# A change to a kernel

A Trainium2 kernel in Tile. Each change is traced through the code before it is run; then its result is given, and at the end why.

## The inputs

From the reference program:

~~~python
D_MODEL = 1024
BATCH = 1
SEQ = 256
DEPTH = 2
N_MIXERS = 2
PLE_DIM = 256
FFN_HIDDEN = ((8 * D_MODEL // 3 + 255) // 256) * 256
DA_HEADS = 8
DA_HEAD_DIM = D_MODEL // (2 * DA_HEADS)
Q_BLOCK = 128
NA_HEADS = 16
NA_HEAD_DIM = D_MODEL // NA_HEADS
GRID_W = 64
NA_KR = 8
NA_KC = 16
NORM_EPS = 1e-6
SUBLN_EPS = 1e-5
N_HEADS = 16
HEAD_DIM = D_MODEL // N_HEADS
HD = N_HEADS * HEAD_DIM
D_FF = ((8 * D_MODEL + 3 * 256 - 1) // (3 * 256)) * 256
BLOCK_Q = 128
N_A = DEPTH // 2
N_B = DEPTH - N_A
EPS = 1e-6
_drawn_inputs = setup_inputs
def setup_inputs(seed=0):
    out = dict(first_inputs(seed))
    for name, value in second_inputs(seed + 1).items():
        if name != "x":
            out[name + "_2"] = value
    return out
def setup_inputs(seed=0):
    import zlib
    import numpy as np
    out = dict(_drawn_inputs(seed))
    spreads = {}
    factors = {'norm_ple': 5.791,
     'da_lambda_k1': 8.0,
     'da_lambda_q2': 8.0,
     'na_b_qkv': 3.836,
     'attn_norm_g_2': 2.789,
     'shared_norm_g_2': 3.397,
     'shared_b_f_2': 5.372,
     'shared_k_norm_g_2': 8.0,
     'fox_q_norm_g_2': 8.0,
     'ple_norm_g_2': 8.0}
    for name, (base, spread) in spreads.items():
        noise = np.random.default_rng([zlib.crc32(name.encode()), seed]).standard_normal(out[name].shape)
        drawn = base * np.exp(spread * noise) if base else spread * noise
        out[name] = __import__('jax').numpy.asarray(drawn.astype(out[name].dtype))
    for name, factor in factors.items():
        out[name] = (out[name] * factor).astype(out[name].dtype)
    return out
~~~

## The kernel

This version passes the check below. Parts that the changes do not touch are left out, as marked.

~~~python
import math
from contextlib import ExitStack
import concourse.bass as bass
import concourse.tile as tile
from concourse import mybir
from concourse.masks import make_identity
from concourse._compat import with_exitstack
F32 = mybir.dt.float32
F32R = mybir.dt.float32r
AF = mybir.ActivationFunctionType
ALU = mybir.AluOpType
AX = mybir.AxisListType
P = 128
S = 256
D = 1024
F = 2816
DC = D // P
CG = 512
NH = 16
EPS = 1e-6
SUBLN_EPS = 1e-5
BIG = 3.4e38
NEG = -1e30
LAM_INIT = 0.8 - 0.6 * math.exp(-0.3 * 0)
G_MIX, G_FFN, G_PLE, G_FIN = (0, 8), (16, 24), (32, 40), 48
G_ATT2, G_SH, G_FFN2, G_PLE2 = (56, 64), 72, (80, 88), (96, 104)
G_SUB, G_BNA = 112, 113
NG = G_BNA + 24
class Weights:
    def __init__(self, nc, raw, wh, wl, specs, ahead):
        self.nc, self.raw, self.wh, self.wl = nc, raw, wh, wl
        self.specs, self.ahead = specs, ahead
        self.ready, self.i, self.n = [], 0, 0
    def _fetch(self):
        nc = self.nc
        nk, ncol, parts = self.specs[self.n]
# ... lines 37 to 43 left out
        c0 = 0
# ... lines 45 to 59 left out
    def take(self, n=1):
        while self.n < len(self.specs) and self.n < self.i + n + self.ahead:
            self._fetch()
        got = self.ready[self.i : self.i + n]
        self.ready[self.i : self.i + n] = [None] * n
        self.i += n
        return got
@with_exitstack
def two_blocks_kernel(ctx: ExitStack, tc: tile.TileContext, a: dict, out: bass.AP):
    nc = tc.nc
    PS = bass.MemoryType.PSUM
# ... lines 71 to 82 stand in the diff
    psb = pool("psb", 4, space=PS)
    specs = []
    def add(ap, cols, k0=0, k1=None):
        k1 = ap.shape[0] if k1 is None else k1
        for k in range(k0, k1, 4 * P):
            e = min(k1, k + 4 * P)
            specs.append(((e - k) // P, cols[1] - cols[0], [ap[k:e, cols[0] : cols[1]]]))
    def add_pair(ap0, c0, ap1, c1, w):
        for k in (0, 4 * P):
            specs.append(
                (4, 2 * w, [ap0[k : k + 4 * P, c0 : c0 + w], ap1[k : k + 4 * P, c1 : c1 + w]])
            )
    g512 = lambda i: (i * CG, i * CG + CG)
# ... lines 96 to 105 stand in the diff
        add_pair(gw, g0 + 5 * CG, uw, u0 + 5 * CG, 256)
        for cg in range(2):
            add(down, g512(cg))
        for cg in range(2):
            add(pgate, g512(cg))
    def tail_specs(l):
        if l < 2:
            wo = a["da_w_o"][0] if l == 0 else a["na_w_o"][0]
            add_tail(wo, a["ple_w_proj"][l], (a["ffn_w_gate"][l], 0), (a["ffn_w_up"][l], 0),
                     a["ffn_w_down"][l], a["ple_w_gate"][l])
        else:
            i = l - 2
            wo = a["sb_w_o_2"][0] if i == 0 else a["fox_w_o_2"][0]
# ... lines 119 to 150 stand in the diff
        c = cst.tile([P, n], F32, tag=tag, name=tag)
        nc.gpsimd.memset(c, fill)
        return c
    def select(ap, n, base, cm, step, fill):
        nc.gpsimd.affine_select(
            out=ap, in_=ap, pattern=[[step, n]], compare_op=ALU.is_ge, fill=fill, base=base,
            channel_multiplier=cm,
        )
# ... lines 159 to 161 left out
    nc.scalar.activation(nd, nd, AF.Abs)
    nc.vector.tensor_scalar(nd, nd, -1.0, None, op0=ALU.mult)
    ndist = [nd[:, P:384], nd[:, 0:S]]
    wmask = const("wmask", 64, 0.0)
    for r in range(2):
# ... lines 167 to 183 stand in the diff
    lsum = cst.tile([P, 2], F32, tag="lsum", name="lsum")
    for m in range(2):
        nc.vector.tensor_tensor(out=junk[:, 0:64], in0=lrow[:, 2 * m], in1=lrow[:, 2 * m + 1],
                                op=ALU.mult)
        nc.vector.tensor_reduce(out=lsum[:, m : m + 1], in_=junk[:, 0:64], axis=AX.X, op=ALU.add)
    nc.scalar.activation(lsum, lsum, AF.Exp)
    nlam = cst.tile([P, 1], F32, tag="nlam", name="nlam")
    nc.vector.tensor_tensor(out=nlam, in0=lsum[:, 1:2], in1=lsum[:, 0:1], op=ALU.subtract)
    nc.vector.tensor_scalar(nlam, nlam, -LAM_INIT, None, op0=ALU.add)
    sub8 = cst.tile([P, 1], F32, tag="sub8", name="sub8")
    nc.vector.tensor_scalar(sub8, gc[:, G_SUB : G_SUB + 1], 1.0 - LAM_INIT, None, op0=ALU.mult)
    bq8 = cst.tile([P, 8], F32, tag="bq8", name="bq8")
# ... lines 196 to 209 left out
    def nm(s):
        cnt[0] += 1
        return f"{s}_{cnt[0]}"
    utile = lambda shape, dt=F32: up.tile(shape, dt, tag="u", name=nm("u"))
    stile = lambda shape, dt=F32: st.tile(shape, dt, tag="st", name=nm("st"))
    bank = lambda: psb.tile([P, 512], F32, tag="psb", name=nm("b"))
    mbank = lambda: mmp.tile([P, 512], F32, tag="mm", name=nm("mm"))
    small = lambda n=1: sm.tile([P, 8], F32, tag="sm", name=nm("sm"))[:, 0:n]
    def split_out(hi, lo, src, scale=None, bias=None):
        if bias is not None:
            nc.scalar.activation(hi, src, AF.Identity, bias=bias)
            nc.vector.scalar_tensor_tensor(out=lo, in0=src, scalar=bias, in1=hi.bitcast(F32),
                                           op0=ALU.add, op1=ALU.subtract)
        elif scale is not None:
            nc.scalar.activation(hi, src, AF.Copy, scale=scale)
            nc.vector.scalar_tensor_tensor(out=lo, in0=src, scalar=scale, in1=hi.bitcast(F32),
                                           op0=ALU.mult, op1=ALU.subtract)
        else:
            nc.scalar.activation(hi, src, AF.Copy)
            nc.vector.tensor_tensor(out=lo, in0=src, in1=hi.bitcast(F32), op=ALU.subtract)
    def power(v, n=1):
        nc.gpsimd.tensor_tensor(out=v, in0=v, in1=mhalf[:, 0:n], op=ALU.pow)
    def norm_x(gains):
        res = [[] for _ in gains]
        for t in range(2):
            xs = [(utile([P, DC, P], F32R), utile([P, DC, P], F32R)) for _ in gains]
            for c4 in range(0, DC, 4):
                b = bank()
                for c in range(c4, c4 + 4):
                    nc.tensor.transpose(b[:, (c - c4) * P : (c - c4 + 1) * P],
                                        h[t][:, c * P : (c + 1) * P], ident)
                for c in range(c4, c4 + 4):
                    for (hi, lo), g in zip(xs, gains):
                        split_out(hi[:, c], lo[:, c], b[:, (c - c4) * P : (c - c4 + 1) * P],
                                  scale=g[:, c : c + 1])
            for r, x in zip(res, xs):
# ... lines 246 to 256 stand in the diff
            xh, xl = x[0][:, k], x[1][:, k]
            nc.tensor.matmul(ps, xh, w[1][:, k], start=first and k == 0, stop=False)
            nc.tensor.matmul(ps, xh, w[0][:, k], start=False, stop=False)
            nc.tensor.matmul(ps, xl, w[0][:, k], start=False, stop=last and k == n - 1)
    def chunks(x, k0, n, t=None):
# ... lines 262 to 297 stand in the diff
    for hd in range(NH):
        nc.gpsimd.dma_start(out=rt[7 * hd : 7 * hd + 7, :], in_=a["na_rpb"][0, hd, 4:11, :])
    nc.gpsimd.tensor_copy(rr_[0:112], rt[0:112].unsqueeze(1).to_broadcast([112, 32, RC]))
    rep = drp.tile([112, 64 * RC], F32, tag="rep", name="rep")
# ... lines 302 to 382 stand in the diff
                src = bass.AP(tensor=rep.tensor, offset=rep.offset + row * n + 15,
                              ap=[[RC - 1, 64], [n, 6], [1, 64]])
                nc.gpsimd.dma_start(out=b[64 * r2 : 64 * r2 + 64, j], in_=src)
# ... lines 386 to 492 stand in the diff
            else:
# ... lines 494 to 500 stand in the diff
                    nc.tensor.transpose(b[0:66, (2 * j + t) * P : (2 * j + t + 1) * P],
                                        gas[t][:, h2 + j], ident)
            dst = res[h2 // 4][0:66, h2 % 4 : h2 % 4 + 2].rearrange("p h s -> p (h s)")
# ... lines 504 to 539 stand in the diff
        for t in range(2):
            ps = mbank()[:, 0:NH]
            mm3(ps, x[t], w, True, True)
            f = cst.tile([P, NH], F32, tag=f"f{t}", name=f"f{t}")
            nc.vector.scalar_tensor_tensor(out=f, in0=ps, scalar=rs[t], in1=bfrow, op0=ALU.mult,
# ... lines 545 to 552 left out
        for t in range(2):
            ps = mbank()[:, 0:NH]
            nc.tensor.matmul(ps, tri_le, ls[t], start=True, stop=t == 0)
            if t == 1:
                nc.tensor.matmul(ps, ones, ls[0], start=False, stop=True)
            f = cst.tile([P, NH], F32, tag=f"fc{t}", name=f"fc{t}")
            nc.vector.tensor_copy(f, ps)
# ... lines 560 to 568 stand in the diff
        w = W.take(1)[0]
        pj = [utile([P, D]) for _ in range(2)]
        for t in range(2):
            for cg in range(2):
                ps = mbank()
                mm3(ps, chunks(x, 0, 2, t), tuple(y[:, :, cg * CG : (cg + 1) * CG] for y in w),
                    True, True)
                nc.scalar.activation(pj[t][:, cg * CG : (cg + 1) * CG], ps, AF.Copy)
        return pj
# ... lines 578 to 586 stand in the diff
            if grp < 5:
                pg = project(x)
                pu = project(x)
                n = CG
            else:
# ... lines 592 to 595 left out
            for t in range(2):
                sg = stile([P, CG])[:, 0:n]
                nc.scalar.activation(sg, pg[t], AF.Silu, scale=rs[t])
                nc.vector.scalar_tensor_tensor(out=sg, in0=pu[t], scalar=rs[t], in1=sg,
                                               op0=ALU.mult, op1=ALU.mult)
                b = bank()
                for c in range(n // P):
                    nc.tensor.transpose(b[:, c * P : (c + 1) * P], sg[:, c * P : (c + 1) * P],
                                        ident)
# ... lines 605 to 610 stand in the diff
                w = W.take(1)[0]
                for t in range(2):
                    mm3(ps[t], chunks(aTs[i], 0, 4, t), w, i == 0, False)
            ws = W.take(3)
            for t in range(2):
# ... lines 616 to 619 left out
    def ple(g, pj, last):
        (x,) = norm_x([g])
        rs = [rstd_of(t) for t in range(2)]
        for cg in range(2):
            for t, ps in enumerate(project(x)):
# ... lines 625 to 628 left out
                add_h(t, cg, s)
                if last:
                    nc.sync.dma_start(out=out[0, t * P : (t + 1) * P, cg * CG : (cg + 1) * CG],
                                      in_=h[t][:, cg * CG : (cg + 1) * CG])
    gcol = lambda i: gc[:, i : i + 8]
# ... lines 634 to 646 stand in the diff
        elif l == 3:
            x, xs = norm_x([gcol(G_ATT2[1]), gcol(G_SH)])
            rs = [rstd_of(t) for t in range(2)]
# ... lines 650 to 691 stand in the diff
    "ffn_w_up", "ffn_w_down", "ple_w_proj", "ple_w_gate", "sb_w_qkv_2", "sb_w_o_2",
    "shared_w_kvf_2", "shared_b_f_2", "fox_w_q_2", "fox_w_o_2", "ffn_w_gu_2", "ffn_w_d_2",
    "ple_w_gate_2", "ple_w_proj_2",
]
_ROWS = ["norm_final", "shared_b_f_2"]
# ... lines 697 to 725 left out
~~~

## The check

Each version is built for the chip and then run in the instruction-level simulator with its race detector on. The run must end, and the outputs must be finite and agree with the reference within bounds. A version can fail by a data race, a semaphore race, a deadlock, NaN or inf, wrong values, a read of memory that it has not written, or a refusal by the build. The simulator fills memory that was never written with NaN and refuses most reads of bytes that still belong to an earlier tile. Tile gives a tile its slot at its first write; tiles of one tag take their slots in the order in which the code first writes them, while other ready work may be reordered; a deadlock over slots is found when the kernel is built.

## Change 1, to the kernel above

~~~diff
--- before.py
+++ after.py
@@ -71,12 +71,13 @@
     pool = lambda name, bufs, **kw: ctx.enter_context(tc.tile_pool(name=name, bufs=bufs, **kw))
     cst = pool("cst", 1)
     raw, whp, wlp = pool("raw", 3), pool("wh", 4), pool("wl", 4)
-    up = pool("u", 18)
-    st = pool("st", 4)
-    ep = pool("e", 3)
+    up = pool("u", 17)
+    pxp = pool("px", 1)
+    st = pool("st", 6)
+    ep = pool("e", 4)
     atp = pool("at", 2)
     bp = pool("bias", 2)
-    sm = pool("sm", 16)
+    sm = pool("sm", 24)
     rp = pool("rp", 4)
     drp = pool("drp", 1, space=bass.MemoryType.DRAM)
     mmp = pool("mmp", 4, space=PS)
@@ -96,10 +97,10 @@
     def add_tail(wo, proj, gate, up_, down, pgate):
         gw, g0 = gate
         uw, u0 = up_
-        specs.append((2, D, [proj]))
         for half in range(2):
             for cg in range(2):
                 add(wo, g512(cg), half * 4 * P, half * 4 * P + 4 * P)
+        specs.append((2, D, [proj]))
         for g in range(5):
             add(gw, (g0 + g * CG, g0 + g * CG + CG))
             add(uw, (u0 + g * CG, u0 + g * CG + CG))
@@ -119,32 +120,38 @@
             gu = a["ffn_w_gu_2"][i]
             add_tail(wo, a["ple_w_proj_2"][i], (gu, 0), (gu, F), a["ffn_w_d_2"][i],
                      a["ple_w_gate_2"][i])
+    def add256(ap, c):
+        specs.append((8, 256, [ap[:, c : c + 256]]))
     for l in range(4):
         if l < 3:
             w = (a["da_w_qkv"], a["na_w_qkv"], a["sb_w_qkv_2"])[l][0]
-            for g in (4, 5, 0, 2, 1, 3):
+            for g in (0, 2, 4, 5):
                 add(w, g512(g))
+            for c in (512, 768):
+                add256(w, c)
+                add256(w, D + c)
         else:
-            w = a["shared_w_kvf_2"]
-            for g in (2, 3):
-                add(w, g512(g))
+            w, wq = a["shared_w_kvf_2"], a["fox_w_q_2"][0]
             specs.append((8, NH, [w[:, 2 * D : 2 * D + NH]]))
-            for g in (0, 1):
-                add(w, g512(g))
-            for g in (0, 1):
-                add(a["fox_w_q_2"][0], g512(g))
+            add(w, g512(0))
+            add(wq, g512(0))
+            add(w, g512(2))
+            add(w, g512(3))
+            for c in (512, 768):
+                add256(w, c)
+                add256(wq, c)
         tail_specs(l)
+    ident = cst.tile([P, P], F32, tag="ident", name="ident")
+    make_identity(nc, ident)
     h = []
     for t in range(2):
         ht = cst.tile([P, D], F32, tag=f"h{t}", name=f"h{t}")
         nc.scalar.dma_start(out=ht, in_=a["x"][0, t * P : (t + 1) * P, :])
         h.append(ht)
     gc = cst.tile([P, NG], F32, tag="gc", name="gc")
-    nc.gpsimd.dma_start(out=gc, in_=a["gains"])
+    nc.sync.dma_start(out=gc, in_=a["gains"])
     W = Weights(nc, raw, whp, wlp, specs, 2)
     W.take(0)
-    ident = cst.tile([P, P], F32, tag="ident", name="ident")
-    make_identity(nc, ident)
     mhalf = cst.tile([P, 8], F32, tag="mhalf", name="mhalf")
     nc.gpsimd.memset(mhalf, -0.5)
     def const(tag, n, fill):
@@ -167,17 +174,14 @@
         m = wmask[64 * r : 64 * r + 64]
         select(m[:, 0:48], 48, 8, -1, 1, NEG)
         select(m[:, 16:64], 48, 7 - 16, 1, -1, NEG)
-    smask = const("smask", 384, 0.0)
-    select(smask[:, 0:128], 128, -1, -1, 1, NEG)
-    select(smask[:, 256:384], 128, -1, -1, 1, NEG)
+    smask = const("smask", P, 0.0)
+    select(smask, P, -1, 1, -1, NEG)
     cmask = const("cmask", 256, 0.0)
     select(cmask[:, 128:256], 128, 0, 1, -1, NEG)
     ones = const("ones", P, 1.0)
-    tri_ge = const("tri_ge", P, 1.0)
-    select(tri_ge, P, 0, 1, -1, 0.0)
     tri_le = const("tri_le", P, 1.0)
     select(tri_le, P, 0, -1, 1, 0.0)
-    junk = cst.tile([P, D], F32, tag="junk", name="junk")
+    junk = cst.tile([P, CG], F32, tag="junk", name="junk")
     lrow = cst.tile([P, 4, 64], F32, tag="lrow", name="lrow")
     nc.gpsimd.dma_start(out=lrow.rearrange("p a b -> p (a b)"),
                         in_=a["lam"].to_broadcast([P, 256]))
@@ -246,11 +250,15 @@
                 r.append(x)
         return res
     def rstd_of(t):
-        r = rp.tile([P, 1], F32, tag="rs", name=nm("rs"))
-        nc.scalar.activation(junk, h[t], AF.Square, accum_out=r)
-        nc.gpsimd.tensor_scalar(r, r, 1.0 / D, EPS, op0=ALU.mult, op1=ALU.add)
-        power(r)
-        return r
+        r = rp.tile([P, 2], F32, tag="rs", name=nm("rs"))
+        for cg in range(2):
+            nc.scalar.activation(junk, h[t][:, cg * CG : (cg + 1) * CG], AF.Square,
+                                 accum_out=r[:, cg : cg + 1])
+        r0 = r[:, 0:1]
+        nc.gpsimd.tensor_tensor(out=r0, in0=r0, in1=r[:, 1:2], op=ALU.add)
+        nc.gpsimd.tensor_scalar(r0, r0, 1.0 / D, EPS, op0=ALU.mult, op1=ALU.add)
+        power(r0)
+        return r0
     def mm3(ps, x, w, first, last):
         n = w[0].shape[1]
         for k in range(n):
@@ -262,36 +270,44 @@
         if t is None:
             return tuple(y[:, k0 : k0 + n] for y in x)
         return tuple(y[:, k0 : k0 + n, t * P : (t + 1) * P] for y in x)
-    def project(x, ncol=CG):
+    def project(x):
         w = W.take(2)
         res = []
         for t in range(2):
             ps = mbank()
             for k in range(2):
-                mm3(ps[:, 0:ncol], chunks(x[t], 4 * k, 4), w[k], k == 0, k == 1)
+                mm3(ps, chunks(x[t], 4 * k, 4), w[k], k == 0, k == 1)
             res.append(ps)
         return res
+    def project256(x):
+        w = W.take(1)[0]
+        res = []
+        for t in range(2):
+            ps = mbank()[:, 0:256]
+            mm3(ps, x[t], w, True, True)
+            res.append(ps)
+        return res
+    def project_n(x, n):
+        return project(x) if n == 4 else project256(x)
     def keep_v(x, rs):
         v = [utile([P, D]) for _ in range(2)]
         for g in range(2):
             for t, ps in enumerate(project(x)):
                 nc.scalar.activation(v[t][:, g * CG : (g + 1) * CG], ps, AF.Copy, scale=rs[t])
         return v
-    def keep_t(x, rs, evac):
-        r = utile([P, 4, S])
+    def keep_t(x, rs, r, c0, n, evac):
         stg = []
-        for t, ps in enumerate(project(x)):
+        for t, ps in enumerate(project_n(x, n)):
             s = stile([P, CG])
-            nc.scalar.activation(s, ps, AF.Copy, scale=rs[t])
+            nc.scalar.activation(s[:, 0 : n * P], ps, AF.Copy, scale=rs[t])
             stg.append(s)
-        for c2 in range(0, 4, 2):
+        for c2 in range(0, n, 2):
             b = bank()
             for c in range(2):
                 for t in range(2):
                     nc.tensor.transpose(b[:, (2 * c + t) * P : (2 * c + t + 1) * P],
                                         stg[t][:, (c2 + c) * P : (c2 + c + 1) * P], ident)
-            evac(r, b, c2)
-        return r
+            evac(r[:, c2 : c2 + 2], b, c0 + c2)
     RC = 31
     rr_ = utile([P, 32, RC])
     rt = cst.tile([P, RC], F32, tag="rpb", name="rpb")
@@ -302,81 +318,10 @@
     for i in range(2):
         nc.gpsimd.dma_start(out=rep[:, i * 32 * RC : (i + 1) * 32 * RC],
                             in_=rr_[0:112].rearrange("p a b -> p (a b)"))
-    def evac_copy(scale):
-        def f(r, b, c2):
-            nc.scalar.activation(r[:, c2 : c2 + 2].rearrange("p c s -> p (c s)"), b, AF.Copy,
-                                 scale=scale)
-        return f
-    def evac_each(scale=None, bias=None):
-        def f(r, b, c2):
-            for c in range(2):
-                src = b[:, c * S : (c + 1) * S]
-                if bias is None:
-                    nc.scalar.activation(r[:, c2 + c], src, AF.Copy, scale=scale(c2 + c))
-                else:
-                    nc.scalar.activation(r[:, c2 + c], src, AF.Identity, scale=scale,
-                                         bias=bias(c2 + c))
-        return f
-    def diff_heads(grp, qT, kT, v):
-        oT = (utile([P, 4, S], F32R), utile([P, 4, S], F32R))
-        for c in range(4):
-            hd = grp * 4 + c
-            slope = 2.0 ** (-(hd + 1))
-            bt = bank()
-            aT = atp.tile([P, 2, S], F32, tag="at", name=nm("at"))
-            btv = bt.rearrange("p (k q) -> p k q", k=2)
-            rrs = []
-            bs = [bank(), bank()]
-            for t in range(2):
-                for m in range(2):
-                    r0 = 64 * m
-                    nc.tensor.matmul(bs[m][:, t * S : (t + 1) * S],
-                                     qT[r0 : r0 + 64, c, t * P : (t + 1) * P],
-                                     kT[r0 : r0 + 64, c, :], start=True, stop=True)
-            for t in range(2):
-                e = ep.tile([P, 2, S], F32, tag="e", name=nm("e"))
-                mn, ss = small(2), small(2)
-                for m in range(2):
-                    nc.vector.tensor_tensor_reduce(
-                        out=e[:, m], in0=bs[m][:, t * S : (t + 1) * S], in1=ndist[t],
-                        scale=-slope, scalar=BIG, op0=ALU.add, op1=ALU.min,
-                        accum_out=mn[:, m : m + 1])
-                    nc.scalar.activation(e[:, m], e[:, m], AF.Exp, bias=mn[:, m : m + 1],
-                                         scale=-1.0, accum_out=ss[:, m : m + 1])
-                rr, cf = small(2), small()
-                nc.vector.reciprocal(rr, ss)
-                nc.vector.scalar_tensor_tensor(out=cf, in0=ss[:, 0:1], scalar=nlam,
-                                               in1=rr[:, 1:2], op0=ALU.mult, op1=ALU.mult)
-                nc.vector.scalar_tensor_tensor(out=e[:, 0], in0=e[:, 1], scalar=cf, in1=e[:, 0],
-                                               op0=ALU.mult, op1=ALU.add)
-                for k in range(2):
-                    nc.tensor.transpose(btv[:, k, t * P : (t + 1) * P],
-                                        e[:, 0, k * P : (k + 1) * P], ident)
-                nc.vector.tensor_copy(aT[:, :, t * P : (t + 1) * P],
-                                      btv[:, :, t * P : (t + 1) * P])
-                rrs.append(rr)
-            bo = bank()
-            on = stile([P, 2, P])
-            for t in range(2):
-                o = bo[:, t * P : (t + 1) * P]
-                for k in range(2):
-                    nc.tensor.matmul(o, aT[:, k, t * P : (t + 1) * P],
-                                     v[k][:, hd * P : (hd + 1) * P], start=k == 0, stop=k == 1)
-                r0 = rrs[t][:, 0:1]
-                f = small()
-                nc.scalar.activation(junk[:, 0:P], o, AF.Square, scale=r0, accum_out=f)
-                nc.gpsimd.tensor_scalar(f, f, 1.0 / P, SUBLN_EPS, op0=ALU.mult, op1=ALU.add)
-                power(f)
-                nc.gpsimd.tensor_tensor(out=f, in0=f, in1=r0, op=ALU.mult)
-                nc.scalar.activation(on[:, t], o, AF.Copy, scale=f)
-            bx = bank()
-            for t in range(2):
-                nc.tensor.transpose(bx[:, t * P : (t + 1) * P], on[:, t], ident)
-            split_out(oT[0][:, c], oT[1][:, c], bx[:, 0:S], scale=sub8)
-        return oT
-    def na_bias(hp):
+    nb_dram = drp.tile([8, P, 768], F32, tag="nb", name="nb_dram")
+    def na_bias_prepare(hp):
+        n = 64 * RC
         b = bp.tile([P, 2, 6, 64], F32, tag="bias", name=nm("nb"))
-        n = 64 * RC
         for r2 in range(2):
             for j in range(2):
                 row = (2 * hp + j) * 7 + 1 - r2
@@ -386,107 +331,167 @@
         bm = b.rearrange("p j e c -> p (j e) c")
         nc.vector.tensor_tensor(out=bm, in0=bm, in1=wmask.unsqueeze(1).to_broadcast([P, 12, 64]),
                                 op=ALU.add)
-        return b.rearrange("p j e c -> p j (e c)")
-    def softmax_rows(b, bias, e):
-        mn, ss = small(), small()
-        nc.vector.tensor_tensor_reduce(out=e, in0=b, in1=bias, scale=-1.0, scalar=BIG, op0=ALU.add,
-                                       op1=ALU.min, accum_out=mn)
+        nc.gpsimd.dma_start(out=nb_dram[hp], in_=b.rearrange("p j e c -> p (j e c)"))
+    def evac_copy(scale):
+        def f(r, b, c0):
+            nc.scalar.activation(r.rearrange("p c s -> p (c s)"), b, AF.Copy, scale=scale)
+        return f
+    def evac_each(scale, bias=None):
+        def f(r, b, c0):
+            for c in range(2):
+                src = b[:, c * S : (c + 1) * S]
+                if bias is None:
+                    nc.scalar.activation(r[:, c], src, AF.Copy, scale=scale(c0 + c))
+                else:
+                    i = bias[1] + c0 + c
+                    nc.scalar.activation(r[:, c], src, AF.Identity, scale=scale,
+                                         bias=bias[0][:, i : i + 1])
+        return f
+    etile = lambda: ep.tile([P, 2, S], F32, tag="e", name=nm("e"))
+    attile = lambda: atp.tile([P, 2, S], F32, tag="at", name=nm("at"))
+    def scores(q, k):
+        bs = [bank(), bank()]
+        for t in range(2):
+            for j in range(2):
+                r0 = 64 * j
+                nc.tensor.matmul(bs[j][:, t * S : (t + 1) * S],
+                                 q[r0 : r0 + 64, t * P : (t + 1) * P], k[r0 : r0 + 64],
+                                 start=True, stop=True)
+        return bs
+    def exp_rows(b, bias, e, mn, ss, scale=-1.0):
+        nc.vector.tensor_tensor_reduce(out=e, in0=b, in1=bias, scale=scale, scalar=BIG,
+                                       op0=ALU.add, op1=ALU.min, accum_out=mn)
         nc.scalar.activation(e, e, AF.Exp, bias=mn, scale=-1.0, accum_out=ss)
-        rr = small()
+    def diff_chunk(hd, q, k, v, oT):
+        slope = 2.0 ** (-(hd + 1))
+        bs = scores(q, k)
+        es = [etile(), etile()]
+        mn, ss, rr, cf = small(4), small(4), small(4), small(2)
+        for t in range(2):
+            for m in range(2):
+                i = 2 * t + m
+                exp_rows(bs[m][:, t * S : (t + 1) * S], ndist[t], es[t][:, m], mn[:, i : i + 1],
+                         ss[:, i : i + 1], scale=-slope)
         nc.vector.reciprocal(rr, ss)
-        nc.vector.tensor_scalar(e, e, rr, None, op0=ALU.mult)
-    def na_heads(grp, qT, kT, v):
-        oT = (utile([P, 4, S], F32R), utile([P, 4, S], F32R))
-        for c in range(4):
-            hp = grp * 4 + c
-            bias = na_bias(hp)
-            bs = [bank(), bank()]
+        r2 = rr.rearrange("p (t m) -> p t m", m=2)
+        s2 = ss.rearrange("p (t m) -> p t m", m=2)
+        nc.vector.scalar_tensor_tensor(out=cf, in0=s2[:, :, 0], scalar=nlam, in1=r2[:, :, 1],
+                                       op0=ALU.mult, op1=ALU.mult)
+        bt = bank()
+        btv = bt.rearrange("p (k q) -> p k q", k=2)
+        for t in range(2):
+            e = es[t]
+            nc.vector.scalar_tensor_tensor(out=e[:, 0], in0=e[:, 1], scalar=cf[:, t : t + 1],
+                                           in1=e[:, 0], op0=ALU.mult, op1=ALU.add)
+            for c in range(2):
+                nc.tensor.transpose(btv[:, c, t * P : (t + 1) * P], e[:, 0, c * P : (c + 1) * P],
+                                    ident)
+        aT = attile()
+        nc.scalar.activation(aT.rearrange("p k q -> p (k q)"), bt, AF.Copy)
+        bo = bank()
+        f = small(2)
+        for t in range(2):
+            o = bo[:, t * P : (t + 1) * P]
+            for c in range(2):
+                nc.tensor.matmul(o, aT[:, c, t * P : (t + 1) * P], v[c][:, hd * P : (hd + 1) * P],
+                                 start=c == 0, stop=c == 1)
+            nc.scalar.activation(junk[:, 0:P], o, AF.Square, accum_out=f[:, t : t + 1])
+        r0 = r2[:, :, 0]
+        nc.gpsimd.tensor_tensor(out=f, in0=f, in1=r0, op=ALU.mult)
+        nc.gpsimd.tensor_tensor(out=f, in0=f, in1=r0, op=ALU.mult)
+        nc.gpsimd.tensor_scalar(f, f, 1.0 / P, SUBLN_EPS, op0=ALU.mult, op1=ALU.add)
+        power(f, 2)
+        nc.gpsimd.tensor_tensor(out=f, in0=f, in1=r0, op=ALU.mult)
+        on = stile([P, 2, P])
+        nc.vector.tensor_tensor(out=on, in0=bo[:, 0:S].rearrange("p (t d) -> p t d", t=2),
+                                in1=f.unsqueeze(2).to_broadcast([P, 2, P]), op=ALU.mult)
+        bx = bank()
+        for t in range(2):
+            nc.tensor.transpose(bx[:, t * P : (t + 1) * P], on[:, t], ident)
+        split_out(oT[0], oT[1], bx[:, 0:S], scale=sub8)
+    def na_chunk(hp, q, k, v, oT):
+        bias = bp.tile([P, 2, 384], F32, tag="bias", name=nm("nb"))
+        nc.gpsimd.dma_start(out=bias.rearrange("p j e -> p (j e)"), in_=nb_dram[hp])
+        bs = scores(q, k)
+        mn, ss, rr = small(4), small(4), small(4)
+        es = [etile(), etile()]
+        for j in range(2):
             for t in range(2):
-                for j in range(2):
-                    r0 = 64 * j
-                    nc.tensor.matmul(bs[j][:, t * S : (t + 1) * S],
-                                     qT[r0 : r0 + 64, c, t * P : (t + 1) * P],
-                                     kT[r0 : r0 + 64, c, :], start=True, stop=True)
-            es = []
-            for j in range(2):
-                e = ep.tile([P, 2, S], F32, tag="e", name=nm("e"))
-                for t in range(2):
-                    o0 = (2 - 2 * t) * 64
-                    softmax_rows(bs[j][:, t * S : (t + 1) * S], bias[:, j, o0 : o0 + S], e[:, t])
-                es.append(e)
-            bo = bank()
-            for j in range(2):
-                bt = bank()
-                btv = bt.rearrange("p (k q) -> p k q", k=2)
-                for t in range(2):
-                    for k in range(2):
-                        nc.tensor.transpose(btv[:, k, t * P : (t + 1) * P],
-                                            es[j][:, t, k * P : (k + 1) * P], ident)
-                aT = atp.tile([P, 2, S], F32, tag="at", name=nm("at"))
-                nc.vector.tensor_copy(aT.rearrange("p k q -> p (k q)"), bt)
-                hd = 2 * hp + j
-                for k in range(2):
-                    nc.tensor.matmul(bo[64 * j : 64 * j + 64, 0:S],
-                                     v[k][:, hd * 64 : (hd + 1) * 64], aT[:, k],
-                                     start=k == 0, stop=k == 1)
-            split_out(oT[0][:, c], oT[1][:, c], bo[:, 0:S],
-                      bias=gc[:, G_BNA + 16 + hp : G_BNA + 17 + hp])
-        return oT
-    def stick_heads(grp, qT, kT, v):
-        oT = (utile([P, 4, S], F32R), utile([P, 4, S], F32R))
-        for c in range(4):
-            bo = bank()
-            for j in range(2):
-                hd = (grp * 4 + c) * 2 + j
-                r0 = 64 * j
-                b = bank()
-                nc.tensor.matmul(b[:, 0:S], kT[r0 : r0 + 64, c, 0:P], qT[r0 : r0 + 64, c, :],
-                                 start=True, stop=True)
-                nc.tensor.matmul(b[:, S:384], kT[r0 : r0 + 64, c, P:S], qT[r0 : r0 + 64, c, P:S],
-                                 start=True, stop=True)
-                zz = ep.tile([P, 2, S], F32, tag="e", name=nm("e"))
-                zm = zz.rearrange("p a b -> p (a b)")[:, 0:384]
-                nc.vector.tensor_tensor(out=zm, in0=b[:, 0:384], in1=smask, op=ALU.add)
-                ss = atp.tile([P, 2, S], F32, tag="at", name=nm("at"))
-                sp = ss.rearrange("p a b -> p (a b)")[:, 0:384]
-                nc.scalar.activation(sp, zm, AF.Abs)
-                nc.scalar.activation(sp, sp, AF.Exp, scale=-1.0)
-                nc.scalar.activation(sp, sp, AF.Ln, bias=1.0)
-                nc.vector.scalar_tensor_tensor(out=sp, in0=zm, scalar=0.0, in1=sp, op0=ALU.max,
-                                               op1=ALU.add)
-                b2 = bank()
-                nc.tensor.matmul(b2[:, 0:384], tri_ge, sp, start=True, stop=False)
-                nc.tensor.matmul(b2[:, P:S], ones, sp[:, S:384], start=False, stop=True)
-                nc.vector.tensor_tensor(out=zm, in0=zm, in1=b2[:, 0:384], op=ALU.subtract)
-                nc.scalar.activation(zm, zm, AF.Exp)
-                o = bo[r0 : r0 + 64]
-                nc.tensor.matmul(o[:, 0:S], v[0][:, hd * 64 : (hd + 1) * 64], zm[:, 0:S],
-                                 start=True, stop=False)
-                nc.tensor.matmul(o[:, P:S], v[1][:, hd * 64 : (hd + 1) * 64], zm[:, S:384],
-                                 start=False, stop=True)
-            split_out(oT[0][:, c], oT[1][:, c], bo[:, 0:S])
-        return oT
-    def fox_rows(ps, rs):
-        s = stile([P, 8, 64])
-        nc.scalar.activation(s.rearrange("p h d -> p (h d)"), ps, AF.Copy, scale=rs)
-        sq = stile([P, 8, 64])
-        nc.scalar.activation(sq.rearrange("p h d -> p (h d)"), s.rearrange("p h d -> p (h d)"),
-                             AF.Square)
-        r = small(8)
-        nc.vector.tensor_reduce(out=r, in_=sq, axis=AX.X, op=ALU.add)
-        nc.gpsimd.tensor_scalar(r, r, 1.0 / 64, EPS, op0=ALU.mult, op1=ALU.add)
-        power(r, 8)
-        ga = bp.tile([P, 8, 66], F32, tag="bias", name=nm("ga"))
-        nc.vector.tensor_tensor(out=ga[:, :, 0:64], in0=s,
-                                in1=r.unsqueeze(2).to_broadcast([P, 8, 64]), op=ALU.mult)
-        return ga
-    def fox_keep(x, rs, fc, g, is_q):
-        res = [utile([P, 4, S]), utile([P, 4, S])]
+                i = 2 * j + t
+                o0 = (2 - 2 * t) * 64
+                exp_rows(bs[j][:, t * S : (t + 1) * S], bias[:, j, o0 : o0 + S], es[j][:, t],
+                         mn[:, i : i + 1], ss[:, i : i + 1])
+        nc.vector.reciprocal(rr, ss)
+        bo = bank()
+        for j in range(2):
+            bt = bank()
+            btv = bt.rearrange("p (k q) -> p k q", k=2)
+            for t in range(2):
+                i = 2 * j + t
+                nc.vector.tensor_scalar(es[j][:, t], es[j][:, t], rr[:, i : i + 1], None,
+                                        op0=ALU.mult)
+                for c in range(2):
+                    nc.tensor.transpose(btv[:, c, t * P : (t + 1) * P],
+                                        es[j][:, t, c * P : (c + 1) * P], ident)
+            aT = attile()
+            nc.scalar.activation(aT.rearrange("p k q -> p (k q)"), bt, AF.Copy)
+            hd = 2 * hp + j
+            for c in range(2):
+                nc.tensor.matmul(bo[64 * j : 64 * j + 64, 0:S], v[c][:, hd * 64 : (hd + 1) * 64],
+                                 aT[:, c], start=c == 0, stop=c == 1)
+        split_out(oT[0], oT[1], bo[:, 0:S], bias=gc[:, G_BNA + 16 + hp : G_BNA + 17 + hp])
+    def stick_chunk(hp, q, k, v, oT):
+        bo = bank()
+        for j in range(2):
+            hd = 2 * hp + j
+            r0 = 64 * j
+            qj, kj = q[r0 : r0 + 64], k[r0 : r0 + 64]
+            b = bank()
+            nc.tensor.matmul(b[:, 0:P], qj[:, 0:P], kj[:, 0:P], start=True, stop=True)
+            nc.tensor.matmul(b[:, P:384], qj[:, P:S], kj, start=True, stop=True)
+            dg = b.rearrange("p (x c) -> p x c", c=S)[:, :, 0:P]
+            nc.vector.tensor_tensor(out=dg, in0=dg,
+                                    in1=smask.unsqueeze(1).to_broadcast([P, 2, P]), op=ALU.add)
+            w = etile().rearrange("p a b -> p (a b)")[:, 0:384]
+            c = etile().rearrange("p a b -> p (a b)")[:, 0:384]
+            nc.scalar.activation(w, b[:, 0:384], AF.Sigmoid)
+            nc.scalar.activation(c, b[:, 0:384], AF.Sigmoid, scale=-1.0)
+            for x0, n in ((0, P), (P, S)):
+                rev = bass.AP(tensor=c.tensor, offset=c.offset + x0 + n - 1,
+                              ap=[list(c.ap[0]), [-1, n]])
+                nc.vector.tensor_tensor_scan(out=rev, data0=rev,
+                                             data1=ones[:, 0:1].to_broadcast([P, n]),
+                                             initial=1.0, op0=ALU.mult, op1=ALU.min)
+            nc.vector.tensor_tensor(out=w[:, 0:383], in0=w[:, 0:383], in1=c[:, 1:384], op=ALU.mult)
+            bt = bank()
+            for x in range(3):
+                nc.tensor.transpose(bt[:, x * P : (x + 1) * P], w[:, x * P : (x + 1) * P], ident)
+            av = attile().rearrange("p k q -> p (k q)")[:, 0:384]
+            nc.scalar.activation(av, bt[:, 0:384], AF.Copy)
+            o = bo[r0 : r0 + 64]
+            nc.tensor.matmul(o[:, 0:S], v[0][:, hd * 64 : (hd + 1) * 64], av[:, 0:S],
+                             start=True, stop=False)
+            nc.tensor.matmul(o[:, P:S], v[1][:, hd * 64 : (hd + 1) * 64], av[:, S:384],
+                             start=False, stop=True)
+        split_out(oT[0], oT[1], bo[:, 0:S])
+    def fox_keep(x, rs, fc, c0, n, is_q):
+        res = [utile([P, 4, S]) for _ in range(n // 2)]
+        nh, h0 = 2 * n, 2 * c0
         gas = []
-        for t, ps in enumerate(project(x)):
-            ga = fox_rows(ps, rs[t])
-            f = fc[t][:, g * 8 : g * 8 + 8].unsqueeze(2)
-            one = ones[:, 0:8].unsqueeze(2)
+        for t, ps in enumerate(project_n(x, n)):
+            s, sq = stile([P, 8, 64])[:, 0:nh], stile([P, 8, 64])[:, 0:nh]
+            nc.scalar.activation(s.rearrange("p h d -> p (h d)"), ps, AF.Copy, scale=rs[t])
+            nc.scalar.activation(sq.rearrange("p h d -> p (h d)"),
+                                 s.rearrange("p h d -> p (h d)"), AF.Square)
+            r = small(nh)
+            nc.vector.tensor_reduce(out=r, in_=sq, axis=AX.X, op=ALU.add)
+            nc.gpsimd.tensor_scalar(r, r, 1.0 / 64, EPS, op0=ALU.mult, op1=ALU.add)
+            power(r, nh)
+            ga = bp.tile([P, 8, 66], F32, tag="bias", name=nm("ga"))[:, 0:nh]
+            nc.vector.tensor_tensor(out=ga[:, :, 0:64], in0=s,
+                                    in1=r.unsqueeze(2).to_broadcast([P, nh, 64]), op=ALU.mult)
+            f = fc[t][:, h0 : h0 + nh].unsqueeze(2)
+            one = ones[:, 0:nh].unsqueeze(2)
             if is_q:
                 nc.gpsimd.tensor_copy(ga[:, :, 64:65], f)
                 nc.gpsimd.tensor_copy(ga[:, :, 65:66], one)
@@ -494,7 +499,7 @@
                 nc.gpsimd.tensor_copy(ga[:, :, 64:65], one)
                 nc.gpsimd.tensor_scalar(ga[:, :, 65:66], f, -1.0, None, op0=ALU.mult)
             gas.append(ga)
-        for h2 in range(0, 8, 2):
+        for h2 in range(0, nh, 2):
             b = bank()
             for j in range(2):
                 for t in range(2):
@@ -504,36 +509,41 @@
             if is_q:
                 nc.scalar.activation(dst, b[0:66], AF.Copy, scale=gqk8[0:66])
             else:
-                nc.scalar.activation(dst, b[0:66], AF.Copy)
+                nc.vector.tensor_copy(dst, b[0:66])
         return res
-    def fox_heads(grp, qa, ka, v):
-        oT = (utile([P, 4, S], F32R), utile([P, 4, S], F32R))
-        for c in range(4):
-            bo = bank()
-            for j in range(2):
-                hl = 2 * c + j
-                hd = grp * 8 + hl
-                q, k = qa[hl // 4][0:66, hl % 4], ka[hl // 4][0:66, hl % 4]
-                b = bank()
-                e = ep.tile([P, 2, S], F32, tag="e", name=nm("e"))
-                nc.tensor.matmul(b[:, 0:P], q[:, 0:P], k[:, 0:P], start=True, stop=True)
-                nc.tensor.matmul(b[:, S : 2 * S], q[:, P:S], k, start=True, stop=True)
-                softmax_rows(b[:, 0:P], cmask[:, P:S], e[:, 0, 0:P])
-                softmax_rows(b[:, S : 2 * S], cmask, e[:, 1])
-                bt = bank()
-                nc.tensor.transpose(bt[:, 0:P], e[:, 0, 0:P], ident)
-                nc.tensor.transpose(bt[:, P:S], e[:, 1, 0:P], ident)
-                nc.tensor.transpose(bt[:, S:384], e[:, 1, P:S], ident)
-                aT = atp.tile([P, 2, S], F32, tag="at", name=nm("at"))
-                av = aT.rearrange("p k q -> p (k q)")[:, 0:384]
-                nc.vector.tensor_copy(av, bt[:, 0:384])
-                o = bo[64 * j : 64 * j + 64]
-                nc.tensor.matmul(o[:, 0:S], v[0][:, hd * 64 : (hd + 1) * 64], av[:, 0:S],
-                                 start=True, stop=False)
-                nc.tensor.matmul(o[:, P:S], v[1][:, hd * 64 : (hd + 1) * 64], av[:, S:384],
-                                 start=False, stop=True)
-            split_out(oT[0][:, c], oT[1][:, c], bo[:, 0:S])
-        return oT
+    def fox_chunk(hp, q, k, v, oT):
+        bo = bank()
+        es = [etile(), etile()]
+        mn, ss, rr = small(4), small(4), small(4)
+        for j in range(2):
+            b = bank()
+            nc.tensor.matmul(b[:, 0:P], q[0:66, j, 0:P], k[0:66, j, 0:P], start=True, stop=True)
+            nc.tensor.matmul(b[:, S : 2 * S], q[0:66, j, P:S], k[0:66, j], start=True, stop=True)
+            i = 2 * j
+            exp_rows(b[:, 0:P], cmask[:, P:S], es[j][:, 0, 0:P], mn[:, i : i + 1],
+                     ss[:, i : i + 1])
+            exp_rows(b[:, S : 2 * S], cmask, es[j][:, 1], mn[:, i + 1 : i + 2],
+                     ss[:, i + 1 : i + 2])
+        nc.vector.reciprocal(rr, ss)
+        for j in range(2):
+            hd = 2 * hp + j
+            e = es[j]
+            nc.vector.tensor_scalar(e[:, 0, 0:P], e[:, 0, 0:P], rr[:, 2 * j : 2 * j + 1], None,
+                                    op0=ALU.mult)
+            nc.vector.tensor_scalar(e[:, 1], e[:, 1], rr[:, 2 * j + 1 : 2 * j + 2], None,
+                                    op0=ALU.mult)
+            bt = bank()
+            nc.tensor.transpose(bt[:, 0:P], e[:, 0, 0:P], ident)
+            nc.tensor.transpose(bt[:, P:S], e[:, 1, 0:P], ident)
+            nc.tensor.transpose(bt[:, S:384], e[:, 1, P:S], ident)
+            av = attile().rearrange("p k q -> p (k q)")[:, 0:384]
+            nc.scalar.activation(av, bt[:, 0:384], AF.Copy)
+            o = bo[64 * j : 64 * j + 64]
+            nc.tensor.matmul(o[:, 0:S], v[0][:, hd * 64 : (hd + 1) * 64], av[:, 0:S],
+                             start=True, stop=False)
+            nc.tensor.matmul(o[:, P:S], v[1][:, hd * 64 : (hd + 1) * 64], av[:, S:384],
+                             start=False, stop=True)
+        split_out(oT[0], oT[1], bo[:, 0:S])
     def log_sigmoid_cumsum(x, rs):
         w = W.take(1)[0]
         ls, fc = [], []
@@ -560,9 +570,9 @@
             fc.append(f)
         return fc
     def ple_proj(p_ap):
-        pr = stile([P, 2, S])
+        pr = pxp.tile([P, 2, S], F32, tag="pr", name=nm("pr"))
         nc.gpsimd.dma_start(out=pr, in_=p_ap.rearrange("(k p) s -> p k s", p=P))
-        px = utile([P, 2, 2, S], F32R)
+        px = pxp.tile([P, 2, 2, S], F32R, tag="px", name=nm("px"))
         nc.scalar.activation(px[:, 0], pr, AF.Copy)
         nc.vector.tensor_tensor(out=px[:, 1], in0=pr, in1=px[:, 0].bitcast(F32), op=ALU.subtract)
         x = (px[:, 0], px[:, 1])
@@ -578,9 +588,7 @@
     def add_h(t, cg, src):
         d = h[t][:, cg * CG : (cg + 1) * CG]
         nc.vector.tensor_tensor(out=d, in0=src, in1=d, op=ALU.add)
-    def ffn(g):
-        (x,) = norm_x([g])
-        rs = [rstd_of(t) for t in range(2)]
+    def ffn(x, rs, extra):
         aTs = []
         for grp in range(6):
             aT = (utile([P, 4, S], F32R), utile([P, 4, S], F32R))
@@ -605,6 +613,7 @@
                 dst = tuple(y[:, 0 : n // P, t * P : (t + 1) * P] for y in aT)
                 split_out(dst[0], dst[1], b[:, 0:n].rearrange("p (c s) -> p c s", s=P))
             aTs.append(aT)
+            extra(grp)
         for cg in range(2):
             ps = [mbank(), mbank()]
             for i in range(3):
@@ -634,13 +643,19 @@
     for l in range(4):
         if l == 2:
             (x,) = norm_x([g_l2])
-            gf = bp.tile([P, D], F32, tag="bias", name="gf")
-            nc.gpsimd.dma_start(out=gf, in_=a["norm_final"].to_broadcast([P, D]))
+            gf = []
+            for cg in range(2):
+                gt = bp.tile([P, CG], F32, tag="bias", name=nm("gf"))
+                nc.gpsimd.dma_start(out=gt, in_=a["norm_final"][:, cg * CG : (cg + 1) * CG]
+                                    .to_broadcast([P, CG]))
+                gf.append(gt)
             rs = []
             for t in range(2):
                 r1 = rstd_of(t)
-                nc.vector.scalar_tensor_tensor(out=h[t], in0=h[t], scalar=r1, in1=gf,
-                                               op0=ALU.mult, op1=ALU.mult)
+                for cg in range(2):
+                    d = h[t][:, cg * CG : (cg + 1) * CG]
+                    nc.vector.scalar_tensor_tensor(out=d, in0=d, scalar=r1, in1=gf[cg],
+                                                   op0=ALU.mult, op1=ALU.mult)
                 r2 = rstd_of(t)
                 nc.gpsimd.tensor_tensor(out=r2, in0=r2, in1=r1, op=ALU.mult)
                 rs.append(r2)
@@ -650,42 +665,70 @@
         else:
             (x,) = norm_x([gcol(G_MIX[l])])
             rs = [rstd_of(t) for t in range(2)]
-        oTs = []
+        o2 = lambda: (utile([P, 4, S], F32R), utile([P, 4, S], F32R))
+        cut = lambda y, c: tuple(z[:, c] for z in y)
         if l < 3:
+            if l == 0:
+                eq = evac_each(scale=lambda c: 0.125 * 2.0 ** (c + 1))
+                ek, chunk = evac_copy(1.0), diff_chunk
+            elif l == 1:
+                eq = evac_each(scale=0.125, bias=(bq8, 0))
+                ek = evac_each(scale=1.0, bias=(gc, G_BNA + 8))
+                chunk = na_chunk
+            else:
+                eq, ek, chunk = evac_copy(0.125), evac_copy(1.0), stick_chunk
+            q, k = utile([P, 4, S]), utile([P, 4, S])
+            keep_t(x, rs, q, 0, 4, eq)
+            keep_t(x, rs, k, 0, 4, ek)
             v = keep_v(x, rs)
-            for grp in range(2):
-                if l == 0:
-                    eq = evac_each(scale=lambda c, grp=grp: 0.125 * 2.0 ** (grp * 4 + c + 1))
-                    ek, heads = evac_copy(1.0), diff_heads
-                elif l == 1:
-                    eq = evac_each(scale=0.125, bias=lambda c, grp=grp: bq8[:, grp * 4 + c : grp * 4 + c + 1])
-                    ek = evac_each(scale=1.0, bias=lambda c, grp=grp: gc[:, G_BNA + 8 + grp * 4 + c : G_BNA + 9 + grp * 4 + c])
-                    heads = na_heads
-                else:
-                    eq, ek, heads = evac_copy(0.125), evac_copy(1.0), stick_heads
-                qT = keep_t(x, rs, eq)
-                kT = keep_t(x, rs, ek)
-                oTs.append(heads(grp, qT, kT, v))
+            oTs = [o2()]
+            for c in range(4):
+                chunk(c, q[:, c], k[:, c], v, cut(oTs[0], c))
+            oTs.append(o2())
+            for c0 in (4, 6):
+                qk = utile([P, 4, S])
+                keep_t(x, rs, qk[:, 0:2], c0, 2, eq)
+                keep_t(x, rs, qk[:, 2:4], c0, 2, ek)
+                for c in range(2):
+                    chunk(c0 + c, qk[:, c], qk[:, 2 + c], v, cut(oTs[1], c0 - 4 + c))
         else:
+            nc.scalar.preload_act_table_set("natural_log_exp_and_others")
+            fc = log_sigmoid_cumsum(xs, rs)
+            k = fox_keep(xs, rs, fc, 0, 4, False)
+            q = fox_keep(x, rs, fc, 0, 4, True)
             v = keep_v(xs, rs)
-            fc = log_sigmoid_cumsum(xs, rs)
-            ka = [fox_keep(xs, rs, fc, grp, False) for grp in range(2)]
-            for grp in range(2):
-                qa = fox_keep(x, rs, fc, grp, True)
-                oTs.append(fox_heads(grp, qa, ka[grp], v))
-        p_ap = a["pT"][l] if l < 2 else a["pT_2"][l - 2]
-        pj = ple_proj(p_ap)
+            oTs = [o2()]
+            pair = lambda y, c: y[c // 2][:, 2 * (c % 2) : 2 * (c % 2) + 2]
+            for c in range(4):
+                fox_chunk(c, pair(q, c), pair(k, c), v, cut(oTs[0], c))
+            oTs.append(o2())
+            for c0 in (4, 6):
+                k = fox_keep(xs, rs, fc, c0, 2, False)
+                q = fox_keep(x, rs, fc, c0, 2, True)
+                for c in range(2):
+                    fox_chunk(c0 + c, pair(q, c), pair(k, c), v, cut(oTs[1], c0 - 4 + c))
         acc = [[mbank() for _ in range(2)] for _ in range(2)]
         for cg in range(2):
             w = W.take(1)[0]
             for t in range(2):
                 mm3(acc[t][cg], chunks(oTs[0], 0, 4, t), w, True, False)
         ws = W.take(2)
+        part = lambda w, c: tuple(y[:, c : c + 2] for y in w)
+        for cg in range(2):
+            for t in range(2):
+                mm3(acc[t][cg], chunks(oTs[1], 0, 2, t), part(ws[cg], 0), False, False)
         for t in range(2):
             for cg in range(2):
-                mm3(acc[t][cg], chunks(oTs[1], 0, 4, t), ws[cg], False, True)
+                mm3(acc[t][cg], chunks(oTs[1], 2, 2, t), part(ws[cg], 2), False, True)
                 add_h(t, cg, acc[t][cg])
-        ffn(gcol((G_FFN if l < 2 else G_FFN2)[l % 2]))
+        (x,) = norm_x([gcol((G_FFN if l < 2 else G_FFN2)[l % 2])])
+        rs = [rstd_of(t) for t in range(2)]
+        pj = ple_proj(a["pT"][l] if l < 2 else a["pT_2"][l - 2])
+        def extra(grp):
+            if l == 0 and grp < 4:
+                na_bias_prepare(2 * grp)
+                na_bias_prepare(2 * grp + 1)
+        ffn(x, rs, extra)
         ple(gcol((G_PLE if l < 2 else G_PLE2)[l % 2]), pj, l == 3)
 _DIRECT = [
     "x", "norm_final", "da_w_qkv", "da_w_o", "na_w_qkv", "na_rpb", "na_w_o", "ffn_w_gate",
~~~

### Trace

1. The hunks, in order.
- Pools: `u` 18→17, new `px`, `st` 4→6, `e` 3→4, `sm` 16→24.
- Specs: `proj` moves behind `wo`; `add256` is new; the qkv order changes. `ident` moves up and `gc` loads on sync.
- `smask` goes 384→128 columns, `tri_ge` is removed, `junk` goes D→CG.
- `rstd_of` sums two halves in an `rs` tile [P,2]. `project256` and `project_n` are new; `keep_t` writes into a given AP.
- `nb_dram` and `na_bias_prepare`: bias goes through DRAM. `*_chunk` replaces `*_heads`; stick uses sigmoid and a scan.
- `ple_proj` uses `px`; `ffn` takes `x, rs, extra`; `gf` becomes two tiles; the driver loop is rewritten.

2. Does the weight order match the takes? For l<3 the specs are g0, g2, g4, g5 at two entries each, then 512, D+512, 768, D+768. The driver takes q(2), k(2), v(2+2), then q, k, q, k one at a time. Layer 3 lists f, k0, q0, v2, v3, then k, q, k, q; the code calls `log_sigmoid_cumsum`, k, q, `keep_v`, then k, q twice. The tail takes 1, 1, 2 for `wo`, then one for `proj`. Each entry is 2048 elements (8×256, 4×512, 2×1024), and `mm3` in `project256` runs k over 8 against `x[t]` of 8 chunks. The orders agree.

3. Can the 17 `u` slots deadlock? In layer 3, x and xs take 8, k 2, q 2, v 2, oT0 2: 16. The next k makes 17; the next q needs a slot from the first k or q, whose last readers are chunks 0..3, earlier in the code and waiting on nothing later. oT1 is first written in chunk 4: 8+2+2+2+2 = 16. At c0=6, k's first write follows the last read of xs, whose slots are then free, so neither k nor q has to wait for chunk 5. In `ffn`, x 4 + pj 2 + five groups 10 = 16. Group 5's two aT tiles would make 18, but their first write follows the last projections, which free x. No cycle appears.

4. Is stick's algebra right? `select(smask, P, -1, 1, -1, NEG)` keeps 0 where p-1-col ≥ 0, so col<p survives. `dg` addresses columns 0..127 and 256..383, the two diagonal blocks of a layout where 128..383 is q1 by k0,k1. The reversed scan gives c[j] as the product of sigmoid(-z) from j to the block's end; masked entries contribute 1. `w[:, 0:383] * c[:, 1:384]` gives sigmoid(z_j) times the product beyond j. At column 127 the factor c[128] belongs to the other block, but w[127] is sigmoid(-1e30) = 0; column 383 is masked too. Correct.

5. Is the scan legal? `rev` starts at x0+n-1 with step -1: offsets 127 down to 0, and 383 down to 128, all inside the row of 512. Only one streamed input is dense; `ones` is a broadcast at the same partitions. VectorE streams the free dimension, so in place works element by element. How the dependency tracker spans a negative step is not printed.

6. Do the other heads keep their values? In diff, f = sum(o²)·r0·r0 equals the old sum((o·r0)²), and the final factor r0 is kept. `evac_each` receives c0+c2+c, so head 5 uses 2^6 as before. In fox with n=2, nh=4 and h0=2·c0=8 or 12, `res` has one tile and `pair(y, c)` for c in 0,1 stays in `y[0]`. `power(r, nh)` uses at most 8 columns of `mhalf`. These hold.

7. Who writes `nb_dram[hp]` before `na_chunk` reads it? `extra(grp)` for grp 0..3 at l==0 writes 0..7, and layer 1 reads them. The store is `out=nb_dram[hp]` [128,768] from `b.rearrange("p j e c -> p (j e c)")` [128,768]: ranks and byte counts agree. Every other printed DMA has matching shapes, and the load back flattens explicitly.

8. PSUM: `scores` takes two banks, then bt and bo make four; bx waits on bs, already read. `acc` uses all four `mm` banks, and `ple_proj` now follows `add_h`, which frees them. `o[:, P:S]` accumulates after a start over 0:S in its own quadrants. This closes.

9. Space, in bytes per partition before padding, is tight, so it is added up. u 17×4096 = 69632; raw 3×8192 = 24576, provided a raw tile holds a whole spec (its line is left out); wh and wl 65536; px 2048+4096 = 6144; st 12288; e 8192; at 4096; bias 2×3072 = 6144; sm 768; rp 32. Subtotal 197408.

10. Constants: h 8192, ident 512, gc 548, `nd` at least 384 columns 1536, wmask 256, smask 512, cmask 1024, ones 512, tri_le 512, junk 2048, lrow 1024, mhalf 32, rpb 124: 16832. Total 214240 before lsum, bq8, bfrow, f, fc and their like, some 500 more.

11. The Trainium skill's SBUF page gives 224 KiB active less 16 KiB of DMA-descriptor scratch, about 208 KiB = 212992. The sum is over by roughly 1.2 to 1.8 KB. Is it consistent with the passing kernel? The delta is -4096 (u) +6144 (px) +4096 (st) +2048 (e) +256 (sm) +16 (rp) -2048 (bias) -1024 (smask) -512 (tri_ge) -2048 (junk) = +2832. The old total is then about 211400 to 211900, which fits with around 1.1 to 1.6 KB spare. The increase of 2832 is larger than that spare.

12. Ranking: no value, slot or bank fault was found. The space sum exceeds the page's limit, on every schedule and before any simulation. The uncertainty is in the raw tile's unseen size and the approximate limit. The forecast is that the build refuses the kernel for lack of SBUF space.

Verdict before the run: the build refuses it (chance of passing: 39 in 100).

### Result

The version was refused by the build.

~~~text
ValueError: Not enough space for pool "bias" with 6 kb per partition, max_allocated=0 in MemoryType.SB. There was 4.71875 kb per partition left
  Pool allocated at kernel.py:71
  line 766, in kernel: two_blocks_kernel(tc, aps, out)
~~~

## Trying a fix

Steps 9 to 11 found this over-allocation. Pool "bias" needs 6 kb against 4.71875 left; `sm` (24 × 32 bytes) and `rp` (4 padded slots) follow with 0.75 and 0.125. About 2208 bytes must go. Tags `pr` (2048) and `lrow` (1024) hold staging only and fit `st` slots.

~~~diff
--- before.py
+++ after.py
@@ -183,5 +183,5 @@
     select(tri_le, P, 0, -1, 1, 0.0)
     junk = cst.tile([P, CG], F32, tag="junk", name="junk")
-    lrow = cst.tile([P, 4, 64], F32, tag="lrow", name="lrow")
+    lrow = st.tile([P, 4, 64], F32, tag="st", name="lrow")
     nc.gpsimd.dma_start(out=lrow.rearrange("p a b -> p (a b)"),
                         in_=a["lam"].to_broadcast([P, 256]))
@@ -571,5 +571,5 @@
         return fc
     def ple_proj(p_ap):
-        pr = pxp.tile([P, 2, S], F32, tag="pr", name=nm("pr"))
+        pr = stile([P, 2, S])
         nc.gpsimd.dma_start(out=pr, in_=p_ap.rearrange("(k p) s -> p k s", p=P))
         px = pxp.tile([P, 2, 2, S], F32R, tag="px", name=nm("px"))
~~~

The two moves free 3072 bytes against 2208 missing, so roughly 864 stay spare, and every raised buffer count survives. Both tiles are released after reads that follow closely, so six `st` slots should not block. The error named only the outer call, which suggests the whole body was traced and step 7's DMA accepted. Scheduling, the reversed scan and numerical agreement have still not been exercised, and carry the remaining risk. Chance of passing: 72 in 100.

The patched version passed the check.

The run confirms that the freed bytes let every pool fit and that values, races and slots hold; the patched version was not run on a chip. The patch cures the fault for the check by removing real demand. It gives up `pr`'s own slot in `px`, so its load may now have to wait for an `st` slot. The 2208 and 864 bytes assume pools placed as declared. `st` at 5 with `lrow` moved would also fit that sum. Neither hunk was tested alone.

## Why change 1 failed

The rule is the SBUF budget: the slots of all SBUF pools open at the same time must together fit in a partition, whatever the schedule. The message states the shortage, and the Trainium skill's SBUF page gives about 208 KiB usable. Before the change the smaller `st`, `e` and `sm` and the absence of `px` kept the sum below it. The savings in `u`, the "bias" slots, `smask`, `tri_ge` and `junk` return less than the change adds.

On a chip. The build refuses this version, so no program exists and nothing reaches a chip.

The trace in hindsight. The forecast was right, by the right cause. Steps 9 to 11 decided it: the byte sum, and the growth of 2832, which recounts from the shapes and is 16 less where slots are padded to 32 bytes. The overshoot "roughly 1.2 to 1.8 KB" is for all pools, while the message's figures give 1312 bytes at "bias" alone; with `sm` and `rp` still to place, the whole would be about 2.2 KB, so the estimate was probably low. Step 9 assumed the left-out size of the raw tile, and step 10 guessed "some 500 more" for small constants; the message prints neither, and with about 212,800 as the limit and pools placed in declared order it would imply about 700. Step 11's "around 1.1 to 1.6 KB spare" before the change was, by the same figures, too high: 2816 less 2208 leaves about 608 bytes. That only strengthens its conclusion. One sentence of step 2 is false, without consequence: not every entry is 2048 elements, since the `NH` entry of layer 3 is 8×16 = 128 and the last entry of each `down` column group is 2×512 = 1024. Step 5's doubt about the negative-step scan is settled as far as build and simulator go: the patched version keeps it and passes.

To carry over. When a change adds a pool, raises slot counts or enlarges tiles in a kernel whose SBUF is nearly full, add up the padded bytes per partition of every SBUF pool open at the same time, small constants included, gains and savings alike, against the usable space of about 208 KiB.
